# A change to a kernel

A Trainium2 kernel in raw Bass for eight cores. Each change is traced through the code before it is run; then its result is given, and at the end why.

## The inputs

From the reference program:

~~~python
D_MODEL = 1024
BATCH = 1
SEQ = 1024
DEPTH = 1
CHUNK = 64
MEM_LEN = 256
Q_BLOCK = 128
FOX_HEADS = 8
FOX_HEAD_DIM = 64
FOX_WIDTH = FOX_HEADS * FOX_HEAD_DIM
FORGET_BIAS = 2.0
SSM_GROUP = 16
SSM_WIDTH = 512
SSM_GROUPS = SSM_WIDTH // SSM_GROUP
SSM_STATE = 64
DT_MIN = 1e-3
DT_MAX = 1e-1
CA_HEADS = 8
CA_HEAD_DIM = 64
CA_WIDTH = CA_HEADS * CA_HEAD_DIM
CA_LEFT_CHUNKS = 8
CA_BAND = (CA_LEFT_CHUNKS + 1) * CHUNK
REL_MIN = -(CHUNK - 1)
REL_MAX = 4 * CHUNK
N_REL = REL_MAX - REL_MIN + 1
N_BRANCH = 3
XA_HEADS = 4
XA_HEAD_DIM = D_MODEL // XA_HEADS
D_FF = 2816
CONV_WIDTH = 3
DN_ALPHA = (2 * DEPTH) ** 0.25
DN_BETA = (8 * DEPTH) ** -0.25
LN_EPS = 1e-5
NEG_INF = -1e30
_SPLITS = (FOX_WIDTH, FOX_WIDTH, FOX_WIDTH, FOX_HEADS, SSM_WIDTH,
           CA_WIDTH, CA_WIDTH, CA_WIDTH, D_MODEL, D_MODEL, D_MODEL)
N_IN = sum(_SPLITS)
kernel_name = "hybrid_fox_s5_chunkattn_deepnorm"
~~~

The reference program's inputs, by name, type and shape, before any split over the cores:

~~~text
x: float32 [1, 1024, 1024]
mem: float32 [1, 256, 1024]
w_in: float32 [1, 1024, 6664]
b_in: float32 [1, 6664]
ssm_lambda_re: float32 [1, 32, 64]
ssm_lambda_im: float32 [1, 32, 64]
ssm_log_dt: float32 [1, 32]
ssm_b_re: float32 [1, 32, 64, 16]
ssm_b_im: float32 [1, 32, 64, 16]
ssm_c_re: float32 [1, 32, 16, 64]
ssm_c_im: float32 [1, 32, 16, 64]
ssm_d: float32 [1, 512]
ca_rel_bias: float32 [1, 8, 320]
w_fox_o: float32 [1, 512, 1024]
w_ssm_glu: float32 [1, 512, 2048]
w_ca_o: float32 [1, 512, 1024]
w_o: float32 [1, 1024, 1024]
xa_wq: float32 [1, 1024, 1024]
xa_wkv: float32 [1, 1024, 2048]
xa_wo: float32 [1, 1024, 1024]
ffn_w_up: float32 [1, 1024, 5632]
ffn_conv_w: float32 [1, 3, 2816]
ffn_conv_b: float32 [1, 2816]
ffn_w_down: float32 [1, 2816, 1024]
ln_g: float32 [1, 3, 1024]
ln_b: float32 [1, 3, 1024]
~~~

## The kernel

This version passes the check below. Parts that the changes do not touch are left out, as marked.

~~~python
from contextlib import ExitStack
import concourse.bass as bass
from concourse import mybir
F32 = mybir.dt.float32
F32R = mybir.dt.float32r
BF16 = mybir.dt.bfloat16
ALU = mybir.AluOpType
ACT = mybir.ActivationFunctionType
AXX = mybir.AxisListType.X
CORES = 8
P = 128
D = 1024
S = 1024
KD = D // P
HALF = 512
HD = 64
HEADS = 8
PAIRS = HEADS // 2
QN = S // CORES
HALO = 2
OWN = QN + HALO
NX = S + HALO
PRIOR = NX - OWN
NPB = PRIOR // P
K0 = HALO
# ... lines 26 to 30 left out
XH_HEADS = 4
FF_TILES = 22
# ... lines 33 to 38 left out
TWO_PI = 6.283185307179586
RND = 12582912.0
PI_A = 6.28125
PI_B = 1014.0 / 2 ** 19
PI_C = TWO_PI - PI_A - PI_B
ST = 16
NPRM = 17
VN = 132
PC = 4 * 256
# ... lines 48 to 51 left out
SLOT0, N_SLOTS = {}, 0
# ... lines 53 to 55 left out
NA = SLOT0["fq"]
RAW_A = 2
RING = 4
PAIR_LIST = []
# ... lines 60 to 68 left out
for _m, (_name, _j, _) in enumerate(PAIR_LIST):
    PAIR0.setdefault(_name, _m)
# ... lines 71 to 81 stand in the diff
    place, gate = {n: n % RAW_A for n in range(NA)}, {}
    free = [(-1, b) for b in range(8)] + sorted((m, b) for b, m in EXTRA_HOMES)
    for n in range(NA, N_SLOTS):
# ... lines 85 to 87 left out
HOME, HOME_GATE = homes()
def pair_bank(m):
    name, j, _ = PAIR_LIST[m]
# ... lines 91 to 95 left out
PAIR_BANK = [pair_bank(m) for m in range(len(PAIR_LIST))]
# ... lines 97 to 99 left out
def emptied_count(m):
    act = PAIR_LIST[m][0] in ACT_EMPTIES
    return sum((PAIR_LIST[k][0] in ACT_EMPTIES) == act for k in range(m + 1))
# ... lines 103 to 111 stand in the diff
    BLOCKS += [(SLOT0["fv"] + _s, "fv", _s, b) for b in range(8)]
for _s in range(2):
    BLOCKS += [(SLOT0["ck"] + _s, "ck", 2 * _s + f, c) for f in range(2) for c in range(2)]
for _s in range(2):
    BLOCKS += [(SLOT0["cv"] + _s, "cv", _s, b) for b in range(6)]
FIRST = {}
# ... lines 118 to 124 stand in the diff
TABLE_GROUPS = ST // 2
TURN_AFTER = {FIRST[SLOT0["fk"] + 1] + _h: range(4 * _h, 4 * _h + 4) for _h in range(2)}
G_AFTER = {}
for _t, _b in enumerate([1, 1, 2, 2, 3, 3] + [4, 4, 5, 6, 7, 8, 9, 10, 10, 11]):
# ... lines 129 to 134 left out
_fill = STAGE_PAIRS["gs"][1:] + STAGE_PAIRS["glu"] + STAGE_PAIRS["gate"] + STAGE_PAIRS["foxo"][:2]
FILL_COUNT = (N_UNITS - 1) * [1] + [4]
# ... lines 137 to 144 stand in the diff
def unit_width(u):
    kind, h = UNITS[u]
# ... lines 147 to 156 left out
def hybrid_layer(nc, xT, x_own, memT, w_slots, w_ff, b_ff, b_cols, su_bias, valid_u, valid_k, fox_halo_mask,
                 ca_mask, ca_halo_mask, halo_on, g_row, b_row, back_count, lam_re, lam_im, log_dt, b_re, b_im, c_re, c_im,
                 ssm_d, rel, rel_halo, conv, ln_cols, cum_scratch, out):
    with ExitStack() as ctx:
        sem = lambda name: ctx.enter_context(nc.semaphore(name))
        base, KB = 16512, 1024
        def at(name, kb, cols, dt=F32):
            return nc.alloc_sbuf_tensor_at(name, [P, cols], dt, offset=base + int(kb * KB))
        XH, XL = at("XH", 0, KD * NX, F32R), at("XL", 32.25, KD * NX, F32R)
        WH, WL = at("WH", 80.5, RING * PC, F32R), at("WL", 96.5, RING * PC, F32R)
        KTF, VF = at("KTF", 112.5, PAIRS * S), at("VF", 128.5, 8 * HALF)
        KTC, VC = at("KTC", 144.5, PAIRS * CAK), at("VC", 155.5, 6 * HALF)
        VT = at("VT", 167.5, ST * 2 * VN)
# ... lines 170 to 182 stand in the diff
        HT_ = at("HORNER", 164, 2 * ST * NPB)
        IDN, ONES = at("IDN", 184, P), at("ONES", 184.5, P)
        IDB, CMB = at("IDB", 185, P, BF16), at("CMB", 185.25, P, BF16)
        BC, WARM = at("BC", 185.5, 52), at("WARM", 185.71875, 1)
        CONV, LNC = at("CONV", 185.75, FF_TILES * 4), at("LNC", 186.125, 4 * KD)
        DC = at("DC", 186.375, 8)
        MX = at("MX", 186.5, 8)
        UOWN = at("UOWN", 186.5625, PAIRS * OWN)
        PRM = at("PRM", 188.625, ST * NPRM)
        SP = at("SP", 189.75, 24 * ST)
        BT, CT = at("BT", 191.25, 4 * 256), at("CT", 195.25, ST * 64)
        BP = at("BP", 199.25, 2 * 512)
# ... lines 195 to 201 stand in the diff
        P4, HH = at("P4", 203.375, 4 * OWN), at("HH", 205.4375, 4 * OWN)
        RAWS = [at(f"RAW{b}", kb, 2048) for b, kb in enumerate(
# ... lines 204 to 208 left out
        HT = at("HT", 48.25, 2 * P)
# ... lines 210 to 223 left out
        SXH, HTX = at("SXH", 41.25, MEM), at("HTX", 42.25, 2 * 8)
# ... lines 225 to 232 left out
        PS = ctx.enter_context(nc.psum_tensor("PS", [P, 8 * HALF], F32))
        bank = lambda b: PS[:, b * HALF:(b + 1) * HALF]
        v3 = lambda t, k, n: t[:, :].rearrange("p (k n) -> p k n", k=k)
        v4 = lambda t, k, c, n: t[:, :].rearrange("p (k c n) -> p k c n", k=k, c=c)
        xh, xl = v3(XH, KD, NX), v3(XL, KD, NX)
# ... lines 238 to 244 left out
        utok = v3(UTOK, NPB, HALF)
        pair_out = lambda m, w=OWN: bank(PAIR_BANK[m])[:, 0:2 * w].rearrange("p (f n) -> p f n", f=2)
        def wh(q):
            return WH[:, ring_place(q) * PC:(ring_place(q) + 1) * PC]
# ... lines 249 to 255 stand in the diff
        sub_hi, sub_lo = sem("su_bias_hi"), sem("su_bias_lo")
# ... lines 257 to 263 stand in the diff
        ff_done, cum_out = sem("forget_logits_done"), sem("cum_stored")
        blk_done, blk_free = sem("block_done"), sem("block_copied")
        bt_turned, bt_copied = sem("bt_turned"), sem("bt_copied")
        mags, tt_ready, tt_turned, tj_copied = (sem("magnitudes"), sem("table_ready"), sem("table_turned"),
                                                sem("table_copied"))
        g_done, g_mult, g_used, h0 = sem("g_done"), sem("g_mult"), sem("g_used"), sem("start_state")
        bu, turned, yadd, scanned, back, h_ready, ch, y_done = (
            sem("scan_" + n) for n in ("bu", "turned", "yadd", "scanned", "back", "state", "ch", "y_done"))
        xres_loaded = sem("own_x_loaded")
        qbd_ready = sem("q_halo_ready")
        glu_sig = sem("glu_sigmoid")
        masks_in, halo_in, halo_ready, ca_ready = (sem("chunk_masks_loaded"), sem("halo_bias_loaded"),
                                                   sem("halo_bias_ready"), sem("ca_bias_ready"))
        mb_fox = [sem("fox_rows0"), sem("fox_rows1")]
        mb_ca = [sem("ca_bias0"), sem("ca_bias1")]
        s_ready, s_sum, nmax, exp_done, rsum, p_ready = (sem("att_" + n) for n in (
            "scores", "summed", "nmax", "exp", "rsum", "p_ready"))
        t_ready, t_copied, ht_copied, pv, o_copied = (sem("att_" + n) for n in (
            "turned", "t_copied", "halo_cols", "pv", "o_copied"))
        ffs, ffa, cum_ready, b_ready = (sem("forget_logs"), sem("forget_softplus"), sem("cum_ready"),
                                        sem("b_matrices"))
        y_act = sem("ssm_gelu")
        merged, mem_loaded = sem("merged"), sem("mem_loaded")
        dv = sem("dve_chain")
        lns = [{n: sem(f"ln{k}_{n}") for n in ("mean", "centred", "squared", "var", "veps", "sqrt", "rstd",
                                               "normed0", "normed", "scaled0",
                                               "scaled", "masked")} for k in range(2)]
        ln3 = {n: sem("ln3_" + n) for n in ("params", "turned", "copied", "stats", "step", "sqrt", "ready",
                                              "normed", "scaled", "shifted")}
        xa = {n: sem("xa_" + n) for n in ("q_halo", "s", "max", "nmax", "exp", "rsum", "p", "t", "copied",
                                          "halo_cols", "pv", "out")}
        conv_step, gelu_done = sem("conv_step"), sem("gelu_done")
        out_stored = sem("out_stored")
        spv = lambda j: SP[:, ST * j:ST * j + ST]
        def last_block(n):
            return FIRST.get(n + 1, N_BLOCKS) - 1
        def split_hi(act, q):
            n, h = divmod(q, 2)
            if h == 0:
                act.wait_ge(raw[HOME[n]], 16 * loads_before(n))
                if q >= RING:
# ... lines 305 to 315 stand in the diff
            if PAIR_BEFORE[m] is not None:
                eng.wait_ge(*emptied(PAIR_BEFORE[m]))
        def wait_loaded(pe, m):
            for n in sorted({q // 2 for q in PAIR_PIECE[m]}):
                pe.wait_ge(raw[HOME[n]], 16 * loads_before(n))
        def wait_pair(eng, m):
            eng.wait_ge(pair_done, m + 1)
        def pe_pair(pe, m, x, ready=None):
            dst = pair_out(m)
# ... lines 325 to 327 left out
            for f in range(2):
                for k in range(nk):
                    if ready and f == 0 and k % 4 == 0:
                        pe.wait_ge(*ready(k // 4))
                    w = raw_piece(PAIR_PIECE[m][k // 4])
# ... lines 333 to 346 stand in the diff
                    p0 = {"u": P * b, "fv": K0 + P * b, "cv": CA0 + (64 + P * (b - 1) if b else 0)}[kind]
                    w = slice(kk * 256, kk * 256 + 256)
                    for x_, w_ in ((xh, wh), (xh, wl), (xl, wh)):
                        mm = pe.matmul(dst[:, 0:256], x_[:, k, p0:p0 + P], w_(q)[:, w],
# ... lines 351 to 372 stand in the diff
                act.activation(dst, src[:, 0:256], ACT.Copy).then_inc(blk_free, 1)
            else:
                dst, n, scale, col = {"o": (uown[:, a, :], OWN, 1.0, "su"),
                                      "fk": (ktf[:, a, HALF * b:HALF * b + HALF], HALF, 0.125, "fk"),
                                      "ck": (ktc[:, a, CK_CHUNK * b:CK_CHUNK * (b + 1)], CK_CHUNK, 0.125,
                                             "ck")}[kind]
                c = B_COL[col] + a
                act.activation(dst, src[:, 0:n], ACT.Identity, bias=BC[:, c:c + 1],
                               scale=scale).then_inc(blk_free, 1)
        def pe_prior(pe, t):
# ... lines 383 to 389 stand in the diff
                               start=True, stop=True)
            mm.then_inc(g_done, 1)
        def dve_prior(dve, t):
            g = bank(4 + t % 2)[:, 0:64 * NPB].rearrange("p (n c) -> p n c", c=32)
# ... lines 394 to 514 left out
        def pe_turn(pe, u, g):
# ... lines 516 to 519 left out
            src = prob_tile(u)
# ... lines 521 to 675 left out
        def act_ln_scale(act, which, x, y, w):
            ln = lns[which]
            act.wait_ge(ln["normed"], 1)
            for k in range(4, KD):
                act.activation(y[:, k, :], x[:, k, :], ACT.Identity, bias=ln_col(which, 1, k),
                               scale=ln_col(which, 0, k)).then_inc(ln["scaled"], 1)
# ... lines 682 to 729 left out
        def act_x_turn(act, u):
            src = bank(XT_BANK[u % 2])[:, 0:2 * P].rearrange("p (b q) -> p b q", q=P)
# ... lines 732 to 768 left out
        def pe_down(pe, m):
            wait_banks(pe, m)
            wait_loaded(pe, m)
            dst = bank(PAIR_BANK[m])[:, 0:256]
# ... lines 773 to 803 left out
        def act_rows(act):
# ... lines 805 to 807 left out
            for j in range(4):
                act.activation(quarter(YT, j), quarter(YT, j), ACT.Identity, bias=stat(6),
                               scale=stat(4)).then_inc(ln3["normed"], 1)
        def pool_rows(pool):
            pool.wait_ge(ln3["params"], 32)
# ... lines 813 to 817 left out
        @block.sync
# ... lines 819 to 827 stand in the diff
                    for h in range(2):
                        wait_lo(sp_, 2 * (NA - RAW_A + HOME[n]) + h)
                elif HOME[n] < 4:
                    sp_.wait_ge(blk_done, last_block(NA - 2) + 1)
                else:
                    sp_.wait_ge(blk_done, N_BLOCKS)
# ... lines 834 to 850 stand in the diff
                sp_.dma_start(out[:, j * 256:(j + 1) * 256], quarter(YT, j)).then_inc(out_stored, 16)
# ... lines 852 to 859 stand in the diff
            pool.memset(ONES[:, :], 1.0 / D)
# ... lines 861 to 865 left out
            pool.affine_select(out=IDB[:, :], in_=IDB[:, :], compare_op=ALU.not_equal, fill=1.0,
# ... lines 867 to 874 stand in the diff
                pool_scan(pool, k)
# ... lines 876 to 885 left out
            pool.wait_ge(blk_done, N_BLOCKS)
# ... lines 887 to 928 left out
            for h in range(XH_HEADS):
# ... lines 930 to 932 left out
                src = HTX[:, :].rearrange("p (b q h) -> p b q h", q=HALO, h=XH_HEADS)
                pool.tensor_copy(ptx[:, h % 2, :, 0:HALO], src[:, :, :, h]).then_inc(xa["halo_cols"], 1)
            pool.wait_ge(xa["s"], XH_HEADS + 1)
            for dst, src in ((GROW, g_row), (BROW, b_row)):
                pool.dma_start(dst[:, :], src.partition_broadcast(P)).then_inc(ln3["params"], 16)
            pool_ln_end(pool, 1, rt, OWN)
            pool_rows(pool)
# ... lines 940 to 974 stand in the diff
            act.activation(FFE[0:8, :], FFE[0:8, :], ACT.Ln, bias=DC[0:8, 5:6]).then_inc(ffa, 1)
            def copy_bt():
                for c in range(2):
                    act.wait_ge(bt_turned, c + 1)
                    act.activation(BT[:, c * HALF:(c + 1) * HALF], bank(6 + c), ACT.Copy).then_inc(bt_copied, 1)
            def copy_table(n):
# ... lines 981 to 995 stand in the diff
            act.activation(UOWN[:, :], UOWN[:, :], ACT.Gelu_apprx_tanh).then_inc(y_act, 1)
            def after_pair(m):
                stage, j, _ = PAIR_LIST[m]
# ... lines 999 to 1064 left out
                               ACT.Gelu_apprx_tanh).then_inc(gelu_done, 1)
            act.activation(WARM[:, :], DC[:, 5:6], ACT.Sqrt)
# ... lines 1067 to 1085 stand in the diff
                            mm = pe.transpose(bank(6 + c)[:, i * P:(i + 1) * P],
                                              BP[:, q * 512 + t * P:q * 512 + (t + 1) * P], IDN[:, :])
                        mm.then_inc(bt_turned, 1)
                pe_block(pe, j)
                for n in TURN_AFTER.get(j, ()):
# ... lines 1091 to 1097 stand in the diff
                    for i in range(4):
                        mm = pe.transpose(bank(4 + n % 4)[:, i * P:(i + 1) * P],
# ... lines 1100 to 1140 left out
            def memory_pair(m):
                dst = pair_out(m, 256)
# ... lines 1143 to 1184 left out
        def _(dve):
            count = {"su": 0, "dv": 0}
            def link(ins):
                count["su"] += 1
                ins.then_inc(su, 1)
                dve.wait_ge(su, count["su"])
            def chain(ins):
                count["dv"] += 1
                ins.then_inc(dv, 1)
                dve.wait_ge(dv, count["dv"])
            v = spv
            E = lambda c, m: PRM[:, :].rearrange("p (t n) -> p t n", n=NPRM)[:, :, 8 * c + m]
            Eb = lambda c, m, n: PRM[:, :].rearrange("p (t n) -> p t n", n=NPRM)[
# ... lines 1198 to 1245 stand in the diff
                link(TT(v(16), v(16), v(17), ALU.add))
# ... lines 1247 to 1253 stand in the diff
            TT(v(16), v(3), v(3), ALU.mult)
            link(TT(v(17), v(1), v(1), ALU.mult))
# ... lines 1256 to 1269 left out
            for c, (x1, x2, op) in enumerate(((br, bi, ALU.subtract), (bi, br, ALU.add))):
                TT(t3(BTMP[:, 0:256]), x2, gb(20), ALU.mult)
                link(TT(t3(BBAR[:, c * 256:(c + 1) * 256]), x1, gb(19), ALU.mult))
                for g in range(2):
                    r = slice(64 * g, 64 * g + 64)
                    TT(BP[r, c * 512:(c + 1) * 512].rearrange("p (t c) -> p t c", t=16)[
                        :, :, 16 * g:16 * g + 16],
                       t3(BBAR[r, c * 256:(c + 1) * 256]), t3(BTMP[r, 0:256]), op)
                    link(TS(CT[r, :].rearrange("p (t q c) -> p t q c", t=16, q=2)[
# ... lines 1279 to 1291 stand in the diff
                for m in range(8):
# ... lines 1293 to 1298 left out
                    link(TT(vt[:, :, 0, n0:n0 + n], tmp(0), tmp(1), ALU.subtract))
# ... lines 1300 to 1305 stand in the diff
                TT(table[:, :, 1, :], magnitude, vt[:, :, 1, 0:P], ALU.mult).then_inc(tt_ready, 1)
            def forget_sums():
                link(TS(FFB[0:8, :], FFB[0:8, :], 0.0, None, ALU.min))
# ... lines 1309 to 1312 left out
                TT(FFE[0:8, :], FFE[0:8, :], VK8[0:8, :], ALU.add).then_inc(cum_ready, 1)
            def start_state():
# ... lines 1315 to 1320 left out
                dve.wait_ge(g_used, ST)
# ... lines 1322 to 1332 left out
                for n in range(1, NPB):
# ... lines 1334 to 1337 left out
                    TT(v(9), v(9), v(10), ALU.subtract)
# ... lines 1339 to 1349 stand in the diff
                        start_state()
# ... lines 1351 to 1362 stand in the diff
                if stage in ACT_EMPTIES:
# ... lines 1364 to 1369 left out
                if stage == "glu":
# ... lines 1371 to 1374 left out
                    STT(tg[:, j % 2, 1, :], t, 1.0, ps[:, 0, :], ALU.add, ALU.mult).then_inc(pr_dve, 1)
# ... lines 1376 to 1434 left out
            for i, m in enumerate(STAGE_PAIRS["up"]):
# ... lines 1436 to 1439 left out
                for n in range(3):
                    x_ = ps[:, 0, 2 - n:2 - n + QN]
# ... lines 1442 to 1453 left out
def kernel(**inputs):
# ... lines 1455 to 1461 left out
    part = {n: (w_in[:, a:b], b_in[a:b]) for n, a, b in
# ... lines 1463 to 1474 left out
    for name, count in STAGES:
        if name == "glu":
            pieces += [piece(glu, 0, halves(j, D)) for j in range(KD)]
        elif name in ("gs", "gate"):
            pieces += [piece(mats["gate"], k, span(j + (4 if name == "gs" or j >= 4 else 0)))
                       for j in range(count) for k in (0, 4)]
        elif name in ("foxo", "cao"):
# ... lines 1482 to 1488 left out
    w_slots = np.stack(pieces).reshape(N_SLOTS, 2, P, PC).transpose(0, 2, 1, 3).reshape(N_SLOTS, P, 2 * PC)
# ... lines 1490 to 1502 left out
        "back_count": np.tile(np.arange(P - 1, -1, -1, dtype=f32), (P, 1)),
# ... lines 1504 to 1528 left out
            "valid_k": np.tile(hide(token[K0:] >= 0), (HEADS, 1)),
# ... lines 1530 to 1542 left out
~~~

## The check

Each version is built for the chip and then run in the instruction-level simulator with its race detector on. The run must end, and the outputs must be finite and agree with the reference within bounds. A version can fail by a data race, a semaphore race, a deadlock, NaN or inf, wrong values, a read of memory that it has not written, or a refusal by the build. The simulator fills memory that was never written with NaN and refuses most reads of bytes that still belong to an earlier tile. The race detector takes semaphore waits and drains, with what follows from them, as order. Queue order serves between TensorE's matmuls and transposes, except in the row-tile case below; on another engine it does not order a compute instruction's write after an earlier compute instruction's read, whatever the distance. It also counts as data races, when nothing orders them, two engines on one PSUM bank and 32-partition quadrant, reads included; two matmuls from different row tiles of one tiling mode into one bank and quadrant; and two Pool instructions in which different Q7 cores both read or both write the same 16 partitions, the cores being counted from each operand's start partition. A wait on an engine's compute instruction covers its earlier compute instructions. Most reads of SBUF or PSUM bytes last written under another tensor's name are refused, padding included.

## Change 1, to the kernel above

~~~diff
--- before.py
+++ after.py
@@ -71,11 +71,8 @@
 PAIR_PIECE = {m: pcs for m, (_, _, pcs) in enumerate(PAIR_LIST)}
 STAGE_PAIRS = {n: [m for m, (s, _, _) in enumerate(PAIR_LIST) if s == n] for n, _ in STAGES[5:]}
 SLOT_END = {q // 2: m for m, pcs in PAIR_PIECE.items() for q in pcs}
-LO_POOL = [2, 3]
 def ring_place(q):
     return q % RING
-def lo_count(q):
-    return sum((k in LO_POOL) == (q in LO_POOL) for k in range(q + 1))
 EXTRA_HOMES = ((8, PAIR0["km"] - 1), (9, PAIR0["km"] - 1), (10, PAIR0["km"] - 1), (11, PAIR0["km"] - 1),
                (12, PAIR0["vl"]), (13, PAIR0["xo"]))
 def homes():
@@ -103,9 +100,11 @@
 T_BANK = (2, 6)
 X_BANK, XT_BANK, XV_BANK = (0, 1, 4, 5, 6), (7, 6), (0, 1)
 CK_CHUNK = CAK // 2
-BLOCKS = []
-for _s in range(2):
-    BLOCKS += [(_s, "u", _s, b) for b in range(NPB)] + [(_s, "o", 2 * _s + f, 0) for f in range(2)]
+BLOCKS = [(0, "u", 0, b) for b in range(NPB)] + [(f // 2, "o", f, 0) for f in range(4)]
+BLOCKS += [(1, "u", 1, b) for b in range(NPB)]
+OUTER = 6
+OWN0, U1 = NPB, NPB + 4
+SU_BLOCKS = len(BLOCKS)
 for _s in range(2):
     BLOCKS += [(SLOT0["fk"] + _s, "fk", 2 * _s + f, c) for f in range(2) for c in range(2)]
 for _s in range(2):
@@ -118,7 +117,12 @@
 for _j, (_s, _, _, _) in enumerate(BLOCKS):
     FIRST.setdefault(_s, _j)
 N_BLOCKS = len(BLOCKS)
-EARLY_BLOCKS = 2
+SPLIT_AFTER = {FIRST.get(_s + 1, N_BLOCKS) - 1: _s for _s in range(1, NA)}
+SPLIT_AFTER[U1 + 2] = 0
+def block_bank(j):
+    return j if j < OUTER else (j - OUTER) % 4
+def bank_before(j):
+    return max((i for i in range(j) if block_bank(i) == block_bank(j)), default=None)
 SCAN_LAG = 3
 XRES_TILES = 4
 assert KD * OWN <= XRES_TILES * 2 * VN
@@ -137,8 +141,10 @@
 assert len(FILL_COUNT) == N_UNITS and sum(FILL_COUNT) == len(_fill)
 FILL = [_fill[sum(FILL_COUNT[:u]):sum(FILL_COUNT[:u + 1])] for u in range(N_UNITS)]
 B_COL = {"fk": 0, "ck": 4, "fv": 8, "cv": 12, "su": 16, "fq": 20, "cq": 24, "gate": 28}
-N_SMALL = 15
-EXP_STEP, SIN_STEP = 4, 15
+N_SMALL = 12
+EXP_STEP, SIN_STEP = 3, 14
+FFC = 40
+X_AHEAD = 5
 def gate_tile(m):
     stage, j, _ = PAIR_LIST[m]
     return KD + 2 * j if stage == "gs" or j >= 4 else 2 * j
@@ -170,13 +176,13 @@
         XRAW = at("XRAW", 112.5, KD * NX)
         TT_ = at("TT", 120.5, ST * 2 * P)
         DBL = at("DBL", 128.5, 2 * ST * 64)
-        BTMP = at("BTMP", 136.5, 256)
+        BTMP = at("BTMP", 181.5, 256)
         TJ = at("TJ", 128.5, ST * 2 * P)
         BRAW, CRAW, BBAR = at("BRAW", 167.5, 512), at("CRAW", 169.5, 512), at("BBAR", 171.5, 512)
         FFB, FFE = at("FFB", 173.5, S), at("FFE", 177.5, S)
-        UTOK = at("UTOK", 144.5, NPB * HALF)
-        WFFH, WFFL = at("WFFH", 159, KD * P, F32R), at("WFFL", 163, KD * P, F32R)
-        MG_ = at("MAGS", 159, ST * P)
+        UTOK = at("UTOK", 144.5625, NPB * HALF)
+        WF = at("WF", 159, KD * FFC, F32R)
+        MG_ = at("MAGS", 136.5, ST * P)
         R12 = at("R12", 159, 2 * ST * 2 * NPB)
         ZZ = at("ZZ", 161, 2 * ST * NPB)
         SS = at("SS", 162.5, 2 * ST * NPB)
@@ -195,7 +201,7 @@
         GT = at("GT", 203.25, 2 * 448)
         VK8 = at("VK8", 203.25, S)
         VROW, SUB = at("VROW", 203.25, PRIOR), at("SUB", 191.25, HALF)
-        VROWR, SUBH, SUBL = at("VROWR", 138, PRIOR, F32R), at("SUBH", 193.25, HALF, F32R), at("SUBL", 141.5, HALF, F32R)
+        VROWR, SUBH, SUBL = at("VROWR", 161, PRIOR, F32R), at("SUBH", 193.25, HALF, F32R), at("SUBL", 164.5, HALF, F32R)
         BACKN = at("BACKN", 167, P)
         WFF = at("WFF", 207.25, 64)
         T4, YG = at("T4", 199.25, 4 * OWN), at("YG", 201.3125, 4 * OWN)
@@ -249,7 +255,7 @@
         def wl(q):
             return WL[:, ring_place(q) * PC:(ring_place(q) + 1) * PC]
         def loads_before(n):
-            return sum(HOME[k] == HOME[n] for k in range(n + 1))
+            return sum(HOME[k] == HOME[n] for k in range(1, n + 1))
         def raw_piece(q):
             return RAWS[HOME[q // 2]][:, q % 2 * PC:(q % 2 + 1) * PC]
         params, wff_loaded, sub_loaded = sem("params_loaded"), sem("ff_weights_loaded"), sem("su_bias_loaded")
@@ -257,7 +263,8 @@
         xraw = [sem(f"x_loaded{k}") for k in range(KD)]
         x_hi, x_lo, wff_hi, wff_lo = sem("x_hi"), sem("x_lo"), sem("ff_hi"), sem("ff_lo")
         raw = [sem(f"w_loaded{b}") for b in range(len(RAWS))]
-        w_hi, w_lo, w_lo_pool = sem("w_hi"), sem("w_lo"), sem("w_lo_pool")
+        w0_hi, w0_lo, w_hi, w_lo = sem("w_first_hi"), sem("w_first_lo"), sem("w_hi"), sem("w_lo")
+        rates, ff_lo = sem("rates_loaded"), sem("forget_remainders")
         pair_done, pr_act, pr_dve = sem("pair_done"), sem("pair_emptied_by_act"), sem("pair_emptied_by_dve")
         pool_set, wff_clear, consts = sem("pool_set"), sem("ff_weights_cleared"), sem("consts_built")
         su, sa = sem("setup_dve"), sem("setup_act")
@@ -305,11 +312,12 @@
                     act.wait_ge(blk_done, last_block(n - RING // 2) + 1)
             act.activation(wh(q), raw_piece(q), ACT.Copy).then_inc(w_hi, 1)
         def split_lo(eng, q):
-            eng.wait_ge(w_hi, q + 1)
-            eng.tensor_tensor(wl(q), raw_piece(q), wh(q).bitcast(F32),
-                              ALU.subtract).then_inc(w_lo_pool if q in LO_POOL else w_lo, 1)
+            eng.wait_ge(w_hi, q - 1)
+            eng.tensor_tensor(wl(q), raw_piece(q), wh(q).bitcast(F32), ALU.subtract).then_inc(w_lo, 1)
         def wait_lo(eng, q):
-            eng.wait_ge(w_lo_pool if q in LO_POOL else w_lo, lo_count(q))
+            eng.wait_ge(w_lo, q - 1)
+        wf = v3(WF, KD, FFC)
+        w0_slice = lambda t, k: t(k // 4)[:, k % 4 * 256:k % 4 * 256 + 256]
         def emptied(m):
             return (pr_act if PAIR_LIST[m][0] in ACT_EMPTIES else pr_dve), emptied_count(m)
         def wait_banks(eng, m):
@@ -333,14 +341,50 @@
                     c0 = k % 4 * 256 + f * P
                     mm = pe.matmul(dst[:, f, :], w[:, c0:c0 + P], x[:, k, :], start=(k == 0), stop=(k == nk - 1))
             mm.then_inc(pair_done, 1)
+        def pe_su_bias(pe, j):
+            _, _, a, b = BLOCKS[j]
+            for part in (SUBH, SUBL):
+                mm = pe.matmul(bank(block_bank(j))[:, 0:256], VROWR[32:33, P * b:P * b + P],
+                               part[32:33, 256 * a:256 * a + 256], start=False, stop=(part is SUBL))
+            mm.then_inc(blk_done, 1)
+        def pe_first(pe):
+            pe.wait_ge(wff_lo, 1)
+            for k in range(KD):
+                pe.wait_ge(x_lo, k + 1)
+                for x_ in (xh, xl):
+                    for t in range(2):
+                        mm = pe.matmul(bank(6 + t)[0:FFC, :], wf[:, k, :],
+                                       x_[:, k, K0 + t * HALF:K0 + (t + 1) * HALF],
+                                       start=(k == 0 and x_ is xh), stop=(k == KD - 1 and x_ is xl))
+                if k == KD - 1:
+                    mm.then_inc(ff_done, 1)
+                pe.wait_ge(w0_lo, k + 1)
+                for b in range(OUTER):
+                    for x_, w_ in ((xh, wh), (xh, wl), (xl, wh)):
+                        pe.matmul(bank(b)[:, 0:256], x_[:, k, P * b:P * b + P], w0_slice(w_, k),
+                                  start=(k == 0 and x_ is xh and w_ is wh), stop=False)
+            pe.wait_ge(sub_hi, 2)
+            pe.wait_ge(sub_lo, 1)
+            for j in range(OUTER):
+                pe_su_bias(pe, j)
+        def pe_own(pe, j):
+            s, _, a, _ = BLOCKS[j]
+            if j == OWN0 + 2:
+                pe.wait_ge(raw[HOME[1]], 16)
+            pe.wait_ge(blk_free, bank_before(j) + 1)
+            for k in range(KD):
+                w = raw_piece(2 * s + k // 4)
+                c0 = k % 4 * 256 + a % 2 * P
+                mm = pe.matmul(bank(block_bank(j))[:, 0:OWN], w[:, c0:c0 + P],
+                               XRAW[:, k * NX + PRIOR:(k + 1) * NX], start=(k == 0), stop=(k == KD - 1))
+            mm.then_inc(blk_done, 1)
         def pe_block(pe, j):
             s, kind, a, b = BLOCKS[j]
-            if j == FIRST[s]:
+            if j == (U1 if s == 1 else FIRST[s]):
                 for q in (2 * s, 2 * s + 1):
                     wait_lo(pe, q)
-            if j >= 4:
-                pe.wait_ge(blk_free, j - 3)
-            dst = bank(j % 4)
+            pe.wait_ge(blk_free, bank_before(j) + 1)
+            dst = bank(block_bank(j))
             for k in range(KD):
                 q, kk = 2 * s + k // 4, k % 4
                 if kind in ("u", "fv", "cv"):
@@ -351,22 +395,19 @@
                                        start=(k == 0 and x_ is xh and w_ is wh),
                                        stop=(k == KD - 1 and x_ is xl and kind != "u"))
                 else:
-                    p0, n = {"o": (PRIOR, OWN), "fk": (K0 + HALF * b, HALF),
+                    p0, n = {"fk": (K0 + HALF * b, HALF),
                              "ck": (CA0 + CK_CHUNK * b, CK_CHUNK)}[kind]
                     w = slice(kk * 256 + a % 2 * P, kk * 256 + a % 2 * P + P)
                     for i, (w_, x_) in enumerate(((wh, xh), (wh, xl), (wl, xh))):
                         mm = pe.matmul(dst[:, 0:n], w_(q)[:, w], x_[:, k, p0:p0 + n],
                                        start=(k == 0 and i == 0), stop=(k == KD - 1 and i == 2))
             if kind == "u":
-                pe.wait_ge(sub_hi, 2)
-                pe.wait_ge(sub_lo, 1)
-                for part in (SUBH, SUBL):
-                    mm = pe.matmul(dst[:, 0:256], VROWR[32:33, P * b:P * b + P], part[32:33, 256 * a:256 * a + 256],
-                                   start=False, stop=(part is SUBL))
-            mm.then_inc(blk_done, 1)
+                pe_su_bias(pe, j)
+            else:
+                mm.then_inc(blk_done, 1)
         def act_block(act, j):
             s, kind, a, b = BLOCKS[j]
-            src = bank(j % 4)
+            src = bank(block_bank(j))
             act.wait_ge(blk_done, j + 1)
             if kind in ("u", "fv", "cv"):
                 dst = {"u": utok, "fv": vf, "cv": vc}[kind][:, b, 256 * a:256 * a + 256]
@@ -383,7 +424,7 @@
             pe.wait_ge(tj_copied, TABLE_GROUPS)
             if t >= 2:
                 pe.wait_ge(g_used, t - 1)
-            pe.wait_ge(blk_free, 2 * (NPB + 2))
+            pe.wait_ge(blk_free, SU_BLOCKS)
             for c in range(2):
                 mm = pe.matmul(bank(4 + t % 2)[:, c * 32 * NPB:(c + 1) * 32 * NPB],
                                TJ[:, (2 * t + c) * P:(2 * t + c + 1) * P], utok[:, :, 32 * t:32 * t + 32],
@@ -819,9 +860,13 @@
         def _(sp_):
             def load(n):
                 if n < NA:
-                    if n >= RAW_A:
+                    if n == RAW_A:
+                        sp_.wait_ge(w0_lo, KD)
+                    elif n > RAW_A:
                         for h in range(2):
                             wait_lo(sp_, 2 * (n - RAW_A) + h)
+                    if n in (RAW_A, RAW_A + 1):
+                        sp_.wait_ge(blk_done, OWN0 + 2 * (n - RAW_A) + 2)
                 elif HOME_GATE[n] >= 0:
                     sp_.wait_ge(pair_done, HOME_GATE[n] + 1)
                 elif HOME[n] < RAW_A:
@@ -834,17 +879,10 @@
                 sp_.dma_start(RAWS[HOME[n]][:, :], w_slots[n]).then_inc(raw[HOME[n]], 16)
             for k in range(KD):
                 sp_.dma_start(XRAW[:, k * NX:(k + 1) * NX], xT[k]).then_inc(xraw[k], 16)
-            for n in range(2):
-                load(n)
-            small = ((SP[:, 0:16], lam_re), (SP[:, 16:32], lam_im), (SP[:, 32:48], log_dt),
-                     (BRAW[:, 0:256], b_re), (BRAW[:, 256:512], b_im),
-                     (CRAW[:, 0:256], c_re), (CRAW[:, 256:512], c_im),
-                     (DC[:, 0:4], ssm_d), (DC[0:8, 4:5], b_ff), (DC[:, 6:7], halo_on), (BC[:, :], b_cols),
-                     (CONV[:, :], conv), (LNC[:, :], ln_cols), (BACKN[:, :], back_count), (VK8[0:8, :], valid_k))
-            assert len(small) == N_SMALL
-            for dst, src in small:
-                sp_.dma_start(dst, src).then_inc(params, 16)
-            for n in range(2, N_SLOTS):
+                c0 = k * 256
+                sp_.dma_start(RAWS[HOME[0]][:, c0:c0 + 256], w_slots[0][:, c0:c0 + 256]).then_inc(xraw[k], 16)
+            sp_.wait_ge(xraw[X_AHEAD], 32)
+            for n in range(1, N_SLOTS):
                 load(n)
             for j in range(4):
                 sp_.wait_ge(ln3["shifted"], j + 1)
@@ -852,8 +890,7 @@
             sp_.wait_ge(out_stored, 64)
         @block.gpsimd
         def _(pool):
-            pool.memset(WFFH[:, :].bitcast(F32), 0.0)
-            pool.memset(WFFL[:, :].bitcast(F32), 0.0).then_inc(wff_clear, 1)
+            pool.memset(WF[:, :].bitcast(F32), 0.0).then_inc(wff_clear, 1)
             pool.memset(IDN[:, :], 0.0)
             pool.memset(IDB[:, :], 0.0)
             pool.memset(CMB[:, :], 0.0)
@@ -867,8 +904,15 @@
                                base=0, pattern=[[-1, P]], channel_multiplier=1)
             pool.affine_select(out=CMB[:, :], in_=CMB[:, :], compare_op=ALU.is_ge, fill=NEG,
                                base=0, pattern=[[-1, P]], channel_multiplier=1).then_inc(consts, 1)
-            for q in LO_POOL:
-                split_lo(pool, q)
+            small = ((DC[0:8, 4:5], b_ff), (BC[:, :], b_cols), (BACKN[:, :], back_count),
+                     (DC[:, 6:7], halo_on), (VK8[0:8, :], valid_k),
+                     (BRAW[:, 0:256], b_re), (BRAW[:, 256:512], b_im),
+                     (CRAW[:, 0:256], c_re), (CRAW[:, 256:512], c_im),
+                     (DC[:, 0:4], ssm_d), (CONV[:, :], conv), (LNC[:, :], ln_cols))
+            assert len(small) == N_SMALL
+            pool.wait_ge(xraw[X_AHEAD], 32)
+            for dst, src in small:
+                pool.dma_start(dst, src).then_inc(params, 16)
             pool.wait_ge(cum_ready, 1)
             pool.dma_start(cum_scratch, FFE[0:8, :]).then_inc(cum_out, 16)
             for k in range(ST + 1):
@@ -940,35 +984,42 @@
         @block.scalar
         def _(act):
             act.dma_start(WFF[:, :], w_ff).then_inc(wff_loaded, 16)
+            for dst, src in ((SP[:, 0:16], lam_re), (SP[:, 16:32], lam_im), (SP[:, 32:48], log_dt)):
+                act.dma_start(dst, src).then_inc(rates, 16)
             act.dma_start(VROW[32:33, :], valid_u).then_inc(sub_loaded, 16)
             act.dma_start(SUB[32:33, :], su_bias).then_inc(sub_loaded, 16)
             act.wait_ge(wff_loaded, 16)
             act.wait_ge(wff_clear, 1)
-            act.activation(v3(WFFH, KD, P)[:, :, 0:8], v3(WFF, KD, 8), ACT.Copy).then_inc(wff_hi, 1)
+            act.activation(wf[:, :, 0:8], v3(WFF, KD, 8), ACT.Copy).then_inc(wff_hi, 1)
             for k in range(KD):
-                act.wait_ge(xraw[k], 16)
+                act.wait_ge(xraw[k], 32)
                 act.activation(xh[:, k, :], XRAW[:, k * NX:(k + 1) * NX], ACT.Copy).then_inc(x_hi, 1)
-            for q in range(RING):
-                split_hi(act, q)
+                act.activation(w0_slice(wh, k), w0_slice(raw_piece, k), ACT.Copy).then_inc(w0_hi, 1)
+                if k == 0:
+                    act.wait_ge(rates, 48)
+                    act.activation(spv(4), spv(2), ACT.Exp).then_inc(sa, 1)
+                elif k == 1:
+                    act.wait_ge(su, EXP_STEP)
+                    act.activation(spv(6), spv(5), ACT.Exp).then_inc(sa, 1)
+                    act.activation(spv(23), spv(5), ACT.Exp, scale=float(P)).then_inc(sa, 1)
+                elif k == 4:
+                    act.wait_ge(su, SIN_STEP)
+                    act.activation(spv(11), spv(9), ACT.Sin)
+                    act.activation(spv(12), spv(10), ACT.Sin).then_inc(sa, 1)
             act.wait_ge(sub_loaded, 32)
             act.activation(SUBH[32:33, :], SUB[32:33, :], ACT.Copy).then_inc(sub_hi, 1)
-            act.wait_ge(x_lo, KD)
             act.activation(VROWR[32:33, :], VROW[32:33, :], ACT.Copy).then_inc(sub_hi, 1)
+            for q in range(2, RING):
+                split_hi(act, q)
+            for j in range(OWN0):
+                act_block(act, j)
             act.wait_ge(params, 16 * N_SMALL)
-            act.activation(spv(4), spv(2), ACT.Exp).then_inc(sa, 1)
-            act.wait_ge(su, EXP_STEP)
-            act.activation(spv(6), spv(5), ACT.Exp).then_inc(sa, 1)
-            act.activation(spv(23), spv(5), ACT.Exp, scale=float(P)).then_inc(sa, 1)
-            act.wait_ge(ff_done, 1)
+            for j in range(OWN0, U1):
+                act_block(act, j)
             for t in range(ST):
                 ex = act.activation(MG_[:, t * P:(t + 1) * P], BACKN[:, :], ACT.Exp,
                                     scale=spv(5)[:, t:t + 1])
             ex.then_inc(mags, 1)
-            for j in range(EARLY_BLOCKS):
-                act_block(act, j)
-            act.wait_ge(su, SIN_STEP)
-            act.activation(spv(11), spv(9), ACT.Sin)
-            act.activation(spv(12), spv(10), ACT.Sin).then_inc(sa, 1)
             act.wait_ge(ffs, 3)
             act.activation(FFE[0:8, :], FFE[0:8, :], ACT.Exp, scale=-1.0).then_inc(ffa, 1)
             act.wait_ge(ffa, 1)
@@ -981,15 +1032,16 @@
                 g = TABLE_GROUPS - 1 - n
                 act.wait_ge(tt_turned, n + 1)
                 act.activation(TJ[:, g * HALF:(g + 1) * HALF], bank(4 + n % 4), ACT.Copy).then_inc(tj_copied, 1)
-            for j in range(EARLY_BLOCKS, N_BLOCKS):
-                s = BLOCKS[j][0]
+            for j in range(U1, N_BLOCKS):
+                s = SPLIT_AFTER.get(j)
                 if j == FIRST[SLOT0["fk"]]:
+                    act.wait_ge(b_ready, 1)
                     copy_bt()
                 if j == FIRST[SLOT0["fk"] + 1]:
                     for n in range(TABLE_GROUPS):
                         copy_table(n)
                 act_block(act, j)
-                if j == last_block(s):
+                if s is not None:
                     for q in range(2 * s + RING, min(2 * s + RING + 2, 2 * NA)):
                         split_hi(act, q)
             act.wait_ge(y_done, PAIRS)
@@ -1067,19 +1119,15 @@
             act_rows(act)
         @block.tensor
         def _(pe):
-            pe.wait_ge(wff_lo, 1)
-            for k in range(KD):
-                pe.wait_ge(x_lo, k + 1)
-                for i, (w_, x_) in enumerate(((WFFH, xh), (WFFH, xl), (WFFL, xh))):
-                    for t in range(2):
-                        mm = pe.matmul(bank(4 + t), w_[:, k * P:(k + 1) * P],
-                                       x_[:, k, K0 + t * HALF:K0 + (t + 1) * HALF],
-                                       start=(k == 0 and i == 0), stop=(k == KD - 1 and i == 2))
-            mm.then_inc(ff_done, 1)
-            for j in range(N_BLOCKS):
+            pe_first(pe)
+            pe_block(pe, OUTER)
+            for j in range(OWN0, U1):
+                pe_own(pe, j)
+            for j in range(U1, N_BLOCKS):
                 if j == FIRST[SLOT0["fk"]]:
                     pe.wait_ge(consts, 1)
                     pe.wait_ge(b_ready, 1)
+                    pe.wait_ge(ffs, 2)
                     for c in range(2):
                         for i in range(4):
                             t, q = divmod(4 * c + i, 2)
@@ -1091,7 +1139,6 @@
                     g = TABLE_GROUPS - 1 - n
                     if n == 0:
                         pe.wait_ge(tt_ready, 1)
-                        pe.wait_ge(ffs, 2)
                         pe.wait_ge(bt_copied, 2)
                     elif n >= 4:
                         pe.wait_ge(tj_copied, n - 3)
@@ -1198,48 +1245,28 @@
                 :, :, 8 * c + m:8 * c + m + 1].to_broadcast([P, ST, n])
             TT, TS, STT = dve.tensor_tensor, dve.tensor_scalar, dve.scalar_tensor_tensor
             dve.wait_ge(wff_hi, 1)
-            TT(v3(WFFL, KD, P)[:, :, 0:8], v3(WFF, KD, 8), v3(WFFH, KD, P)[:, :, 0:8].bitcast(F32),
-               ALU.subtract).then_inc(wff_lo, 1)
-            for k in range(KD):
-                dve.wait_ge(x_hi, k + 1)
-                TT(xl[:, k, :], XRAW[:, k * NX:(k + 1) * NX], xh[:, k, :].bitcast(F32),
-                   ALU.subtract).then_inc(x_lo, 1)
-            for q in range(RING):
-                if q not in LO_POOL:
-                    split_lo(dve, q)
-            dve.wait_ge(sub_hi, 1)
-            dve.wait_ge(x_lo, KD)
-            TT(SUBL[32:33, :], SUB[32:33, :], SUBH[32:33, :].bitcast(F32), ALU.subtract).then_inc(sub_lo, 1)
-            link(dve.memset(DC[:, 5:6], 1.0))
-            dve.wait_ge(params, 16 * N_SMALL)
-            link(TS(BC[:, 0:8], BC[:, 0:8], 0.125, None, ALU.mult))
-            TS(BC[:, 28:52], BC[:, 28:52], 0.5, None, ALU.mult)
-            link(TS(v(3), v(0), -1e-4, None, ALU.min))
-            dve.wait_ge(sa, 1)
-            link(TT(v(5), v(3), v(4), ALU.mult))
-            assert count["su"] == EXP_STEP, count
-            link(TT(v(7), v(1), v(4), ALU.mult))
-            link(TS(v(8), v(7), 1.0 / TWO_PI, RND, ALU.mult, ALU.add))
-            link(TS(v(8), v(8), -RND, None, ALU.add))
-            link(STT(v(9), v(8), -PI_A, v(7), ALU.mult, ALU.add))
-            link(STT(v(9), v(8), -PI_B, v(9), ALU.mult, ALU.add))
-            link(STT(v(9), v(8), -PI_C, v(9), ALU.mult, ALU.add))
-            link(TS(v(9), v(9), 0.5, -1.5707963, ALU.mult, ALU.max))
-            link(TS(v(9), v(9), 1.5707963, None, ALU.min))
-            link(STT(v(10), v(9), -1.0, v(9), ALU.mult, ALU.max))
-            link(TS(v(10), v(10), -1.0, 1.5707963267948966, ALU.mult, ALU.add))
-            link(TS(v(10), v(10), 0.0, None, ALU.max))
-            assert count["su"] == SIN_STEP, count
-            dve.wait_ge(ff_done, 1)
-            for t in range(2):
-                TS(FFB[0:8, t * HALF:(t + 1) * HALF], bank(4 + t)[0:8, :], DC[0:8, 4:5], None,
-                   ALU.add).then_inc(ffs, 1)
-            dve.wait_ge(ffs, 2)
-            STT(FFE[0:8, :], FFB[0:8, :], -1.0, FFB[0:8, :], ALU.mult, ALU.max).then_inc(ffs, 1)
-            dve.wait_ge(sa, 4)
-            link(TT(v(13), v(11), v(11), ALU.mult))
-            link(TS(E(0, 0), v(13), -2.0, 1.0, ALU.mult, ALU.add))
-            link(STT(E(1, 0), v(11), 2.0, v(12), ALU.mult, ALU.mult))
+            TT(wf[:, :, 32:40], v3(WFF, KD, 8), wf[:, :, 0:8].bitcast(F32), ALU.subtract).then_inc(wff_lo, 1)
+            def rates_in():
+                link(dve.memset(DC[:, 5:6], 1.0))
+                dve.wait_ge(rates, 48)
+                link(TS(v(3), v(0), -1e-4, None, ALU.min))
+                dve.wait_ge(sa, 1)
+                link(TT(v(5), v(3), v(4), ALU.mult))
+                assert count["su"] == EXP_STEP, count
+            def angles():
+                link(TT(v(7), v(1), v(4), ALU.mult))
+                link(TS(v(8), v(7), 1.0 / TWO_PI, RND, ALU.mult, ALU.add))
+                link(TS(v(8), v(8), -RND, None, ALU.add))
+                link(STT(v(9), v(8), -PI_A, v(7), ALU.mult, ALU.add))
+                link(STT(v(9), v(8), -PI_B, v(9), ALU.mult, ALU.add))
+                link(STT(v(9), v(8), -PI_C, v(9), ALU.mult, ALU.add))
+            def half_angles():
+                link(TS(v(9), v(9), 0.5, -1.5707963, ALU.mult, ALU.max))
+                link(TS(v(9), v(9), 1.5707963, None, ALU.min))
+                link(STT(v(10), v(9), -1.0, v(9), ALU.mult, ALU.max))
+                link(TS(v(10), v(10), -1.0, 1.5707963267948966, ALU.mult, ALU.add))
+                link(TS(v(10), v(10), 0.0, None, ALU.max))
+                assert count["su"] == SIN_STEP, count
             def unit(c, s):
                 TT(v(16), c, c, ALU.mult)
                 link(TT(v(17), s, s, ALU.mult))
@@ -1247,7 +1274,56 @@
                 link(TS(v(16), v(16), -0.5, 1.5, ALU.mult, ALU.add))
                 TT(c, c, v(16), ALU.mult)
                 link(TT(s, s, v(16), ALU.mult))
-            unit(E(0, 0), E(1, 0))
+            def first_step():
+                dve.wait_ge(sa, 4)
+                link(TT(v(13), v(11), v(11), ALU.mult))
+                link(TS(E(0, 0), v(13), -2.0, 1.0, ALU.mult, ALU.add))
+                link(STT(E(1, 0), v(11), 2.0, v(12), ALU.mult, ALU.mult))
+                unit(E(0, 0), E(1, 0))
+            def doubled(m):
+                c, s = E(0, m - 1), E(1, m - 1)
+                TT(v(16), c, c, ALU.mult)
+                link(TT(v(17), s, s, ALU.mult))
+                TT(E(0, m), v(16), v(17), ALU.subtract)
+                link(STT(E(1, m), c, 2.0, s, ALU.mult, ALU.mult))
+                unit(E(0, m), E(1, m))
+            for k in range(KD):
+                dve.wait_ge(x_hi, k + 1)
+                TT(xl[:, k, :], XRAW[:, k * NX:(k + 1) * NX], xh[:, k, :].bitcast(F32),
+                   ALU.subtract).then_inc(x_lo, 1)
+                dve.wait_ge(w0_hi, k + 1)
+                TT(w0_slice(wl, k), w0_slice(raw_piece, k), w0_slice(wh, k).bitcast(F32),
+                   ALU.subtract).then_inc(w0_lo, 1)
+                if k == 0:
+                    rates_in()
+                elif k == 2:
+                    angles()
+                elif k == 3:
+                    half_angles()
+                elif k == 5:
+                    first_step()
+                elif k == 6:
+                    doubled(1)
+            dve.wait_ge(sub_hi, 1)
+            TT(SUBL[32:33, :], SUB[32:33, :], SUBH[32:33, :].bitcast(F32), ALU.subtract).then_inc(sub_lo, 1)
+            for q in range(2, RING):
+                split_lo(dve, q)
+            doubled(2)
+            dve.wait_ge(ff_done, 1)
+            dve.wait_ge(params, 16 * N_SMALL)
+            for t in range(2):
+                dve.tensor_copy(FFE[0:8, t * HALF:(t + 1) * HALF],
+                                bank(6 + t)[32:40, :]).then_inc(ff_lo, 1)
+            dve.wait_ge(ff_lo, 2)
+            for t in range(2):
+                STT(FFB[0:8, t * HALF:(t + 1) * HALF], bank(6 + t)[0:8, :], DC[0:8, 4:5],
+                    FFE[0:8, t * HALF:(t + 1) * HALF], ALU.add, ALU.add).then_inc(ffs, 1)
+            dve.wait_ge(ffs, 2)
+            STT(FFE[0:8, :], FFB[0:8, :], -1.0, FFB[0:8, :], ALU.mult, ALU.max).then_inc(ffs, 1)
+            for m in range(3, 8):
+                doubled(m)
+            link(TS(BC[:, 0:8], BC[:, 0:8], 0.125, None, ALU.mult))
+            TS(BC[:, 28:52], BC[:, 28:52], 0.5, None, ALU.mult)
             link(TT(v(14), v(6), E(0, 0), ALU.mult))
             link(TS(v(14), v(14), -1.0, None, ALU.add))
             link(TT(v(15), v(6), E(1, 0), ALU.mult))
@@ -1279,13 +1355,6 @@
                                 :, :, c, 16 * g:16 * g + 16],
                             t3(CRAW[r, c * 256:(c + 1) * 256]), 1.0 - 2.0 * c, None, ALU.mult))
             dve.engine_nop().then_inc(b_ready, 1)
-            for m in range(1, 8):
-                c, s = E(0, m - 1), E(1, m - 1)
-                TT(v(16), c, c, ALU.mult)
-                link(TT(v(17), s, s, ALU.mult))
-                TT(E(0, m), v(16), v(17), ALU.subtract)
-                link(STT(E(1, m), c, 2.0, s, ALU.mult, ALU.mult))
-                unit(E(0, m), E(1, m))
             def phases():
                 dve.memset(vt[:, :, 0, 0:1], 1.0)
                 link(dve.memset(vt[:, :, 1, 0:1], 0.0))
@@ -1300,6 +1369,7 @@
                     TT(tmp(0), wr, Eb(1, m, n), ALU.mult)
                     link(TT(tmp(1), wi, Eb(0, m, n), ALU.mult))
                     link(TT(vt[:, :, 1, n0:n0 + n], tmp(0), tmp(1), ALU.add))
+            def table_rows():
                 dve.wait_ge(mags, 1)
                 table, magnitude = v4(TT_, ST, 2, P), v3(MG_, ST, P)
                 TT(table[:, :, 0, :], magnitude, vt[:, :, 0, 0:P], ALU.mult)
@@ -1339,11 +1409,11 @@
                     link(TT(v(11), v(11), v(12), ALU.add))
                     TT(v(21), v(9), s(0)[:, :, n], ALU.add)
                     link(TT(v(22), v(11), s(1)[:, :, n], ALU.add))
-                dve.wait_ge(blk_free, 2 * (NPB + 2))
+                dve.wait_ge(blk_free, SU_BLOCKS)
                 TS(uown[:, :, 0:HALO], uown[:, :, 0:HALO], DC[:, 6:7], None, ALU.mult).then_inc(h0, 1)
             forget_sums()
-            for j in range(N_BLOCKS):
-                s = BLOCKS[j][0]
+            for j in range(U1, N_BLOCKS):
+                s = SPLIT_AFTER.get(j)
                 for t in G_AFTER.get(j, ()):
                     dve_prior(dve, t)
                     if t == ST - 1:
@@ -1351,12 +1421,15 @@
                 k = SCAN_AFTER.get(j)
                 if k is not None:
                     dve_scan(dve, k)
-                if j == last_block(s):
+                if s is not None:
                     for q in range(2 * s + RING, min(2 * s + RING + 2, 2 * NA)):
                         split_lo(dve, q)
                     if s == 0:
                         dve.wait_ge(cum_out, 16)
+                        dve.wait_ge(blk_done, U1)
                         phases()
+                    elif s == 1:
+                        table_rows()
             def after_pair(m):
                 stage, j, _ = PAIR_LIST[m]
                 two = slice(2 * j, 2 * j + 2)
~~~

### Trace

1. Hunks in order.
   - The Pool low split (`LO_POOL`) goes.
   - Blocks are reordered: u0 is 0..6, own is 7..10, u1 is 11..17. New names are `SPLIT_AFTER`, `block_bank` and `bank_before`.
   - `N_SMALL` is 12, `EXP_STEP` 3, `SIN_STEP` 14, `FFC` 40.
   - BTMP, UTOK, MAGS, VROWR and SUBL move. WF replaces WFFH/WFFL.
   - `loads_before` skips slot 0.
   - New semaphores are `w0_hi`, `w0_lo`, `rates` and `ff_lo`.
   - `pe_first`, `pe_own` and `pe_su_bias` are added; own blocks now read XRAW and RAW.
   - SP interleaves x and slot 0; Pool loads the small inputs; ACT loads the rates.
   - ACT and DVE setup is interleaved with the splits. `table_rows` leaves `phases`.

2. Addresses.
   - XRAW holds 8·1026·4 = 32832 bytes from 112.5 KB, ending at 144.5625 KB. UTOK starts exactly there and takes 7·512·4 = 14 KB, ending at 158.5625.
   - WF spans 159 to 160.25, VROWR (896·4) 161 to 164.5, SUBL 164.5 to 166.5. BACKN is at 167 and BRAW at 167.5.
   - BTMP spans 181.5 to 182.5, after FFE ends at 181.5.
   - MAGS spans 136.5 to 144.5, after DBL and TT, which both end at 136.5.
   - ACT's VROWR write used to need `act.wait_ge(x_lo, KD)` because it lay over XRAW. It no longer does, so dropping that wait exposes nothing.

3. Does MAGS overwrite live XRAW? It lies over the XRAW tail. ACT writes it after `act_block` 10, whose wait is `blk_done` 11. That covers `pe_own`, the last XRAW reader. PE got there through `x_lo` 8, so the ACT and DVE reads are covered too. DVE's DBL writes in `phases` follow `dve.wait_ge(blk_done, U1)`, again 11. TT is written later on DVE. Closed.

4. TJ (128.5 to 144.5) now overlaps MAGS. `copy_table` waits `tt_turned`, PE waited `tt_ready`, and DVE's increment sits on the second product that reads MAGS. Group 7 goes to 142.5 first. A TJ group g covers TT group g+4, turned four steps earlier. VT (167.5 to 184) covers BTMP, but the last BTMP read is followed by a linked instruction, and `phases` also waits `cum_out`. Closed.

5. Load counts. Each `xraw[k]` gets two DMAs of 16 and every wait asks for 32, the full sum, so no partial count can pass. Slot 0 no longer raises `raw[0]`. Slot 2 is its first increment, and `loads_before(2)` = 1 gives 16. Slots 1 and 3 on `raw[1]` give 16 and 32.
   - Load 2 waits `w0_lo` 8 and `blk_done` 7+0+2 = 9, covering own blocks 7 and 8 on slot 0.
   - Load 3 waits `w_lo` 1 and 2 and `blk_done` 11, covering blocks 9 and 10 on slot 1.
   - PE's `raw[HOME[1]]` wait at block 9 precedes load 3 through that `blk_done`. Its ACT counterpart precedes through `w_lo`.

6. Ring counts. `w_hi` and `w_lo` start at q=2, so q−1 is 1 for q=2, 3 for q=4 and 18 for q=19. The total is 18 pieces, so even the later SP waits can be met.
   - First refill: `SPLIT_AFTER[13] = 0` gives q 4 and 5. `split_hi(4)` waits `blk_done` `last_block(0)+1` = 9, past block 6, the last reader of places 0 and 1. DVE waits `w_hi` 3 and inherits this.
   - Next: at block 17, q 6 and 7 wait for `blk_done` 18, the end of u1.
   - PE at block 11 waits `w_lo` 1 and 2. Block 6 needs no ring wait, because `pe_first` took `w0_lo` to 8.

7. PSUM. Blocks 0..5 use banks 0..5, and block 6 starts bank 0 again. `bank_before(6)` = 0 asks `blk_free` 1, block 7 asks 2, block 10 (bank 0, before it 6) asks 7, and block 11 (bank 1, before it 7) asks 8. ACT frees in that order. In `pe_first` each bank gets one start at k=0, then accumulates; since the Trainium skill's PSUM page says a first matmul clears the bits of its whole bank on the 32-partition quadrants it writes, what matters is that no two groups are open at once in one bank and quadrant, and here each bank holds one group, so that holds. Forget logits use banks 6 and 7 alone.
   - The transposes into 6 and 7 now follow `pe.wait_ge(ffs, 2)`, after DVE's last PSUM read. Tables into 4 and 5 follow ACT's reads of blocks 4 and 5, through `blk_free` 7 at block 10.

8. Is the 40-wide forget product right? Columns 0..7 are high parts, 32..39 the remainders, the middle is zero from `pool.memset(WF...)`. ACT waits `wff_clear`, DVE waits `wff_hi`, PE waits `wff_lo`, so every byte is written and ordered. Rows 32..39 then hold low·(xh+xl), rows 0..7 high·(xh+xl). DVE copies [32:40] to FFE[0:8] starting on a quadrant. Then one instruction takes one PSUM tensor, one SBUF tensor and a pointer scalar, which keeps to the limit of one PSUM tensor input per VectorE instruction. FFE is overwritten only after `ffs` 2, and read after `ff_lo` 2. Closed.

9. `pe_own` operands: RAW columns k%4·256 + a%2·128 match `w0_slice` and the packed pieces. XRAW columns k·1026+896 to (k+1)·1026 are 130 wide, F32 against F32. Slot index f//2 agrees with the tuple. Written under those names by DMA, seen by PE through `w0_lo`, `x_lo` and `raw[1]`. Bias columns 16..19 come from BC, after ACT's `params` wait of 192, and 12 DMAs give 192.

10. Could the DVE scaling of BC collide? It touches 0..7 and 28..51, while ACT reads 16..19 for own blocks. The fk bias columns are read from block 18 on, after ACT's new `b_ready` wait, and DVE's scaling precedes that increment. Closed.

11. Setup counts. Links: memset 1, v3 2, v5 3 = `EXP_STEP`. Angles add 6 to 9, halves add 5 to 14 = `SIN_STEP`. ACT waits 14 in trip 4, DVE supplies it after trip 3, which needs only ACT trips 0..3. `sa` is 1, then 3, then 4; DVE asks 1 at trip 0 and 4 at trip 5. E(·,m) runs 0,1 in the loop, 2 after, 3..7 later, each using m−1, and `unit` and `doubled` link their last writes.

12. Deadlock. After its loop ACT makes `sub_hi`, then splits 2 and 3, needing only load 1, which is ungated. DVE makes `sub_lo` before these splits. PE finishes 0..5, ACT frees them, `params` comes from Pool behind `xraw[5]` alone, so own blocks drain. DVE reaches `ffs` 3 without later ACT work; ACT then supplies `ffa`; cum goes to Pool and returns before `phases`. At block 17 `table_rows` needs `mags`, already issued. ACT at 22 waits for turns after PE blocks 22 and 23, whose `blk_free` needs are 19 and 20, with 22 given. No cycle.

13. BT overlays SUB and SUBH (191.25 to 195.25). ACT's copy follows `act_block(17)`, so `blk_done` 18 covers every bias matmul. WF and VROWR lie where MAGS used to be, so later users (R12, ZZ, SS, HORNER) are past their PE readers if `start_state` writes them; its `g_used` wait follows `pe_prior`, which waits `blk_free` 18. Some lines there are left out.

14. No fault was met. The riskiest new access is ACT's MAGS write over XRAW while own blocks read raw x; `act.wait_ge(blk_done, j + 1)` at j=10 closes it. The remaining risk lies in left-out lines. The forecast is a pass.

Verdict before the run: it passes the check (chance of passing: 83 in 100).

### Result

The version passed the check. It also gave the right result on a Trainium2 chip.

## Why change 1 passed

A near version read memory that it had not written, or went out of bounds:

~~~text
RuntimeError: Attempt to read data for sbuf tensor XRAW_58 (id: 15) accessed memory that's potentially conflicting with
  - UTOK_68 (line 170, 
~~~

From that version to this one:

~~~diff
--- before.py
+++ after.py
@@ -181,5 +181,5 @@
         BRAW, CRAW, BBAR = at("BRAW", 167.5, 512), at("CRAW", 169.5, 512), at("BBAR", 171.5, 512)
         FFB, FFE = at("FFB", 173.5, S), at("FFE", 177.5, S)
-        UTOK = at("UTOK", 144.5, NPB * HALF)
+        UTOK = at("UTOK", 144.5625, NPB * HALF)
         WF = at("WF", 159, KD * FFC, F32R)
         MG_ = at("MAGS", 136.5, ST * P)
~~~

The change adds a late reader of XRAW. `pe_own` takes `XRAW[:, k * NX + PRIOR:(k + 1) * NX]` for blocks 7 to 10, after blocks 0 to 6, while ACT already stores blocks 0 onward with `act_block` into `utok`. PE cannot start block 7 before `blk_free` 2, so the first UTOK writes always come first.

By the code, XRAW is 8·1026·4 = 32832 bytes from 112.5 KB and ends at 144.5625 KB. `UTOK = at("UTOK", 144.5625, NPB * HALF)` starts on that byte. The near version's 144.5 starts 64 bytes lower, on the last 16 floats of XRAW's k = 7 slice, columns 1010 to 1025. `act_block(0)` writes there, then `pe_own` reads it. The message names XRAW as read and UTOK as conflicting; the reader is likely the k = 7 matmul of block 7. The deciding rule is the check's: most reads of bytes last written under another tensor's name are refused.

The old kernel also had UTOK at 144.5. There XRAW was read only by the splits, and PE passed `x_lo` for all eight slices before any block, so every XRAW read was over before ACT wrote UTOK. On a chip the near version would feed u values into the own-block sums; not run.

The trace in hindsight. The forecast was right. Step 2 decided it: 32832 bytes, end at 144.5625, "UTOK starts exactly there". It did not say which write and read would meet otherwise, and step 14 named MAGS over XRAW as riskiest; that access is closed by `blk_done` 11.

Step 12 is false in "needing only load 1, which is ungated": SP runs `sp_.wait_ge(xraw[X_AHEAD], 32)` before it. That wait needs only DMAs already issued, so the absence of a cycle stands.

Step 13 rested partly on left-out lines of `start_state`. The pass settles that doubt for the check, and the correct chip run shows no harm there.

To carry over. When a change makes a staging buffer be read later than before, add up its end in bytes and compare every buffer placed at or below that end whose first write now comes before the last read. An old overlap may have been harmless only because the reads used to finish first.
